# A change to a kernel

A Trainium2 kernel in raw Bass. Each change is traced through the code before it is run; then its result is given, and at the end why.

## The inputs

From the reference program:

~~~python
D_MODEL = 1024
BATCH = 1
SEQ = 256
DEPTH = 2
GRID_W = 64
CTX_LEN = 256
EPS = 1e-6
A_HEADS = 4
A_HEAD_DIM = 128
A_WIDTH = A_HEADS * A_HEAD_DIM
SHORT_CONV_W = 5
DELTA_CHUNK = 64
B_Q_HEADS = 8
B_KV_HEADS = 2
B_HEAD_DIM = 64
B_GROUP = B_Q_HEADS // B_KV_HEADS
B_WIDTH = B_Q_HEADS * B_HEAD_DIM
B_KV_WIDTH = B_KV_HEADS * B_HEAD_DIM
ROPE_AXIS_PAIRS = B_HEAD_DIM // 4
ROPE_THETA = 10000.0
Q_BLOCK = 128
OFF_Z_A = 3 * A_WIDTH
OFF_BA_A = OFF_Z_A + A_WIDTH
OFF_Q_B = OFF_BA_A + 4 * A_HEADS
OFF_K_B = OFF_Q_B + B_WIDTH
OFF_V_B = OFF_K_B + B_KV_WIDTH
HYB_IN_WIDTH = OFF_V_B + B_KV_WIDTH
MIX_WIDTH = A_WIDTH + B_WIDTH
CONF_WIDTH = D_MODEL
CONF_KERNEL = 31
FFN_HIDDEN = ((8 * D_MODEL + 3 * 256 - 1) // (3 * 256)) * 256
N_EVEN = (DEPTH + 1) // 2
N_ODD = DEPTH // 2
F32 = jnp.float32
DEPTH_2 = 1
CHUNK = 64
S5_WIDTH = 512
S5_GROUP = 16
S5_GROUPS = S5_WIDTH // S5_GROUP
S5_STATE = 64
CONV_WIDTH = 512
CONV_K = 3
ATTN_HEADS = 8
HEAD_DIM = 64
N_BRANCH = 3
def setup_inputs(seed=0):
    out = dict(first_inputs(seed))
    for name, value in second_inputs(seed + 1).items():
        if name != "x":
            out[name + "_2"] = value
    return out
def setup_inputs(seed=0):
    import zlib
    import numpy as np
    out = dict(_drawn_inputs(seed))
    spreads = {}
    factors = {'hyb_out_norm': 9.218,
     'hyb_q_norm': 8.0,
     'hyb_k_norm': 8.0,
     'conf_b_in': 6.629,
     'conf_dw_b': 4.382,
     'conf_ln_b': 7.177,
     'conf_b_out': 4.943,
     'b_gate_2': 8.0,
     's5_a_re_2': 64.0,
     's5_a_im_2': 34.496,
     's5_log_dt_2': 37.712,
     's5_b_re_2': 46.912,
     's5_b_im_2': 48.6,
     's5_c_re_2': 48.84,
     's5_c_im_2': 48.08}
    for name, (base, spread) in spreads.items():
        noise = np.random.default_rng([zlib.crc32(name.encode()), seed]).standard_normal(out[name].shape)
        drawn = base * np.exp(spread * noise) if base else spread * noise
        out[name] = __import__('jax').numpy.asarray(drawn.astype(out[name].dtype))
    for name, factor in factors.items():
        out[name] = (out[name] * factor).astype(out[name].dtype)
    return out
~~~

## The kernel

This version passes the check below. Parts that the changes do not touch are left out, as marked.

~~~python
from contextlib import ExitStack
import numpy as np
import concourse.bass as bass
from concourse import mybir
F32 = mybir.dt.float32
BF16 = mybir.dt.bfloat16
ALU = mybir.AluOpType
ACT = mybir.ActivationFunctionType
AXX = mybir.AxisListType.X
P = 128
D = 1024
T = 256
KT = D // P
TT = T // P
# ... lines 15 to 20 left out
FFN_H = 2816
NF = FFN_H // P
NF2 = 4 * D // P
HYB_T = 1296
HYB_TC = HYB_T // 4
CTX_T = 272
V2C = 260
BIG = 1.0e30
LEVELS = 7
S5T = 16
HALF_PI = float(np.pi / 2)
PI = float(np.float32(np.pi))
# ... lines 33 to 52 stand in the diff
    ("conf_ln_g", 8), ("conf_ln_b", 8), ("hyb_conv", 12 * CONV_A), ("g_pre_mix_2", 8),
# ... lines 54 to 61 left out
def offsets(table):
    at, out = 0, {}
# ... lines 64 to 67 left out
COL_AT, NCOLS = offsets(COLS)
ROW_AT, NROWS = offsets(ROWS)
# ... lines 70 to 97 left out
        self.engine, self.sem, self.n = engine, sem, 0
    def mark(self, ins):
        self.n += 1
        ins.then_inc(self.sem, 1)
    def sync(self):
        self.engine.wait_ge(self.sem, self.n)
# ... lines 104 to 115 left out
USE = {}
def take_y(name):
    before = BANKS.n[4:7]
    USE[name] = BANKS.take(7), before
# ... lines 120 to 135 left out
for _l in range(1, LEVELS):
# ... lines 137 to 187 left out
USE["row", 5] = BANKS.turn(2, (2, 3))
# ... lines 189 to 217 stand in the diff
def build(nc, w, cols_in, rows_in, consts_in, b_out_in, c_bd_in, glu_in, b_in, x_in, ctx_in, out):
    ctx = ExitStack()
    with ctx:
        def sb(name, n, dt=F32):
            return ctx.enter_context(nc.sbuf_tensor(name, [P, n], dt))
        def sem(name):
            return ctx.enter_context(nc.semaphore(name))
        def view(t, at, *dims):
            n = int(np.prod(dims))
            v = t[:, at:at + n]
            if len(dims) == 2:
                return v.rearrange("p (a b) -> p a b", a=dims[0])
            if len(dims) == 3:
                return v.rearrange("p (a b c) -> p a b c", a=dims[0], b=dims[1])
            return v
        def bc_in(ap, n):
            return ap.unsqueeze(2).to_broadcast([ap.shape[0], ap.shape[1], n])
        def bc_out(ap, n):
            return ap.unsqueeze(1).to_broadcast([ap.shape[0], n, ap.shape[1]])
# ... lines 237 to 241 left out
        aT_t = sb("aT", KT * 2 * T)
        aT = view(aT_t, 0, KT, 2 * T)
# ... lines 244 to 248 left out
        arena = sb("arena", 16384)
        tok_t = sb("tok", TT * (HYB_T - 512) + TT * CTX_T)
        z_t = sb("z", TT * 512)
        o_t = sb("o", 1024)
        yT_t = sb("yT", KT * T)
# ... lines 254 to 256 left out
        cond = sb("cond", 16)
        mod_t = sb("mod", 2 * 96)
# ... lines 259 to 263 left out
        psum = ctx.enter_context(nc.psum_tensor("psum", [P, 8 * 512], F32))
        def bank(use):
            b = use[0] if isinstance(use, tuple) else use
            return psum[:, 512 * b:512 * b + 512]
        Y = psum[:, 2048:4096].rearrange("p (t n) -> p t n", t=TT)
        def slot(c):
            s = c % SLOTS
            return ring[:, s * SLOT:(s + 1) * SLOT]
        def col(name):
            at, n = COL_AT[name]
            return cols[:, at:at + n]
        def row(name):
            at, n = ROW_AT[name]
            return rows[:, at:at + n]
# ... lines 278 to 283 stand in the diff
        sin_t = const("sin").rearrange("p (t n) -> p t n", t=TT)
# ... lines 285 to 309 left out
        X = view(arena, 0, 8, 512)
        XT = view(arena, 4096, 8, 512)
# ... lines 312 to 340 left out
        cu = view(arena, 0, KT, T + CONF_K - 1)
        cc = view(arena, 2304, KT, T)
# ... lines 343 to 349 stand in the diff
        bank_free = [sem(f"bank_free{b}") for b in range(8)]
# ... lines 351 to 356 stand in the diff
        mod_ready = sem("mod_ready")
# ... lines 358 to 375 left out
        ln_sd, ln_x, conf_out = sem("ln_sd"), sem("ln_x"), sem("conf_out")
# ... lines 377 to 383 stand in the diff
        fa_mx, fa_exp, fa_norm, fa_half = sem("fa_mx"), sem("fa_exp"), sem("fa_norm"), sem("fa_half")
        gates_ready, merged = sem("gates_ready"), sem("merged")
        uT, q2T, k2T = (view(arena, 1024 * n, 4, T) for n in range(3))
        v2 = view(arena, 3072, TT, 2 * V2C)
# ... lines 388 to 392 left out
        bbd = view(arena, 7208, 2, 4, P)
# ... lines 394 to 400 left out
        etab = view(rowbc, 0, 2, 2, T)
        s5_m1, s5_m2 = diag[:, 0:512], diag[:, 512:1024]
        s5_wt, s5_zt = nrm_t[:, 0:512], nrm_t[:, 512:1024]
        s5_n1, s5_n2 = nrm_t[:, 1024:1536], nrm_t[:, 1536:2048]
        s_ri = view(z_t, 0, 2, 2, T)
# ... lines 406 to 426 left out
        def wait_full(eng, use):
            eng.wait_ge(bank_full[use[0]], use[1] + 1)
        def wait_read(eng, use):
            eng.wait_ge(bank_free[use[0]], use[1] + 1)
        def filled(ins, use):
            ins.then_inc(bank_full[use[0]], 1)
        def freed(ins, use):
# ... lines 434 to 467 stand in the diff
            sp.wait_ge(stored, 16 * TT)
        @block.tensor
        def _(pe):
            mm = nc.tensor.matmul
            def wait_ring(c, i=0):
                pe.wait_ge(ring_ready[c % SLOTS], 16 * (c // SLOTS + 1) + 16 * i)
# ... lines 474 to 478 left out
            def norm(i):
                pe.wait_ge(norm_x, 2 * (i + 1))
                src = ybuf if i == 0 else nrm
                for kp, use in enumerate(USE[f"norm{i}"]):
                    transposes(use, [src[:, t, k * P:(k + 1) * P]
                                     for k in (2 * kp, 2 * kp + 1) for t in range(TT)])
# ... lines 485 to 501 stand in the diff
                              weights[:, k * P:(k + 1) * P], rhs(k), start=(k == 0), stop=(k == KT - 1))
                return last
# ... lines 504 to 508 left out
            def wait_y(p):
# ... lines 510 to 512 left out
                for q, count in enumerate(before):
                    if count:
                        pe.wait_ge(bank_free[4 + q], count)
            def out_rows(c0, lhs, p, wait=None, bias=False):
# ... lines 517 to 522 left out
                for c in range(4):
                    wait_ring(c0 + c)
                    for kk in range(2):
# ... lines 526 to 528 left out
                        for t in range(TT):
                            for half in range(2):
                                at = kk * D + half * 512
# ... lines 532 to 538 left out
            def ffn(name, n, p, gated):
                c0, uses, at_out = FIRST[name], USE[name], (2 if gated else 1) * D
# ... lines 541 to 555 left out
                def block_out(c, use, parity, i=0, stop=False):
# ... lines 557 to 564 left out
                    else:
                        last.then_inc(ring_used, 1)
# ... lines 567 to 571 left out
                with pe.Fori(0, turns) as i:
                    for q in range(SLOTS):
                        j = 2 + q
                        block_in(c0 + j, uses[j], i)
                        block_out(c0 + j - 1, uses[j - 1], (j - 1) % 2, i)
                for j in range(2 + SLOTS * turns, n):
# ... lines 578 to 610 stand in the diff
            transposes(USE["att_qk"][2], [kctx[:, 0, :], kctx[:, 1, :], rot_a[:, 0, 512:640], rot_a[:, 1, 512:640]])
# ... lines 612 to 651 left out
            for n in range(6):
                wait_read(pe, USE["to_tok"][n])
                src = ktok[:, n, :] if n < 4 else qtok[:, n - 4, :]
# ... lines 655 to 911 left out
        def _(act):
# ... lines 913 to 921 left out
            def norm_stats(i):
                src = ybuf if i == 0 else h
                for t in range(TT):
                    if i == 0:
                        act.wait_ge(ctx_loaded, 16)
                    elif i == 1:
                        act.wait_ge(x_loaded, 16)
                    else:
                        act.wait_ge(h_ready, 2 * (i - 2) + t + 1)
                    fn(nrm[:, t, :], src[:, t, :], ACT.Square,
                       accum_out=nss[:, 2 * i + t:2 * i + t + 1]).then_inc(norm_ss, 1)
                act.wait_ge(norm_ms, i + 1)
                fn(nsd[:, 2 * i:2 * i + 2], nms[:, 2 * i:2 * i + 2], ACT.Sqrt).then_inc(norm_sd, 1)
            def norm_evac(i):
                at = T if i == 0 else 0
                for kp in (1, 3):
                    use = USE[f"norm{i}"][kp]
                    wait_full(act, use)
                    for j in range(2):
                        k = 2 * kp + j
                        last = fn(aT[:, k, at:at + T], bank(use)[:, j * T:(j + 1) * T], ACT.Identity,
                                  scale=ngain[:, i, k:k + 1], bias=nshift[:, i, k:k + 1])
                    freed(last, use)
            def row_copy(p):
                for half, use in enumerate(USE["row", p]):
                    wait_full(act, use)
                    freed(fn(rowbc[:, half * 512:half * 512 + 512], bank(use), ACT.Copy), use)
            def post_stats(p):
                use = USE["y", p][0]
                wait_full(act, use)
                for t in range(TT):
                    fn(ybuf[:, t, :], Y[:, t, :], ACT.Square,
                       accum_out=pss[:, 2 * p + t:2 * p + t + 1]).then_inc(post_ss, 1)
                act.wait_ge(post_ms, p + 1)
                fn(psd[:, 2 * p:2 * p + 2], pms[:, 2 * p:2 * p + 2], ACT.Sqrt).then_inc(post_sd, 1)
            def ffn(name, n, func, stage):
                uses = USE[name]
                def one(j, i=0):
                    act.wait_ge(bank_full[uses[j][0]], uses[j][1] + 1 + i)
                    if j >= 2:
                        act.wait_ge(bank_free[uses[j - 2][0]], uses[j - 2][1] + 1 + i)
                    fn(sg[:, j % 2, :], bank(uses[j])[:, 0:T], func).then_inc(act_on, 1)
                for j in range(2):
                    one(j)
                turns = (n - 2) // SLOTS
                with act.Fori(0, turns) as i:
                    for q in range(SLOTS):
                        one(2 + q, i)
                for j in range(2 + SLOTS * turns, n):
                    one(j)
# ... lines 972 to 1056 left out
            for n, use in enumerate(USE["to_feat"]):
                wait_full(act, use)
                dst = kT[:, n // 2, :, (n % 2) * P:(n % 2 + 1) * P] if n < 4 else qT[:, :, (n - 4) * P:(n - 3) * P]
# ... lines 1060 to 1085 left out
            row_copy(0)
            post_stats(0)
# ... lines 1088 to 1093 stand in the diff
            norm_stats(3)
            norm_evac(3)
            for c in range(8):
                use = USE["conf_i"][c]
                wait_full(act, use)
                if c >= 2:
                    wait_read(act, USE["conf_i"][c - 2])
                fn(csig[:, c % 2, :], bank(use)[:, T:2 * T], ACT.Sigmoid,
                   bias=col("conf_b_in")[:, 8 + c:9 + c]).then_inc(csig_ready, 1)
            for k in range(KT):
                act.wait_ge(ln_x, k + 1)
                fn(csq[:, k, :], cc[:, k, :], ACT.Square).then_inc(csq_done, 1)
            wait_read(act, USE["ln"][1])
            fn(crs, crs, ACT.Sqrt).then_inc(ln_sd, 1)
            for k in range(KT):
# ... lines 1109 to 1134 stand in the diff
            act.wait_ge(half_ready, 1)
            act.wait_ge(s5_arg, 1)
            fn(sin_h, phi, ACT.Sin, scale=PI).then_inc(s5_trig, 1)
            fn(cos_h, s5_b, ACT.Sin, scale=-PI, bias=halfpi[:, :]).then_inc(s5_trig, 1)
# ... lines 1139 to 1144 stand in the diff
            def rest():
                for b, use in enumerate(USE["in_b"]):
# ... lines 1147 to 1167 left out
            for n in range(NATT + 5):
                if n < NATT:
# ... lines 1170 to 1174 left out
                    width = (t + 1) * P
# ... lines 1176 to 1196 left out
            wait_read(act, USE["in_g"][23])
# ... lines 1198 to 1207 left out
        def _(dve):
            v = nc.vector
# ... lines 1210 to 1221 stand in the diff
                if layer == 0:
                    todo.append((0, 0, "g_mix_pre", 1))
# ... lines 1224 to 1228 left out
                if layer == 0:
# ... lines 1230 to 1232 left out
                    for p, name in ((4, "g_post_mix_2"), (5, "g_post_mlp_2")):
# ... lines 1234 to 1239 stand in the diff
                dve.wait_ge(norm_ss, 2 * (i + 1))
                mean_eps(nms[:, 2 * i:2 * i + 2], nss[:, 2 * i:2 * i + 2], D).then_inc(norm_ms, 1)
                dve.wait_ge(norm_sd, i + 1)
                ch(v.reciprocal(nrs[:, 2 * i:2 * i + 2], nsd[:, 2 * i:2 * i + 2]))
                src, dst = (ybuf, ybuf) if i == 0 else (h, nrm)
                if i == 1:
                    dve.wait_ge(x_loaded, 16)
                for t in range(TT):
                    ts(dst[:, t, :], src[:, t, :], nrs[:, 2 * i + t:2 * i + t + 1], None, ALU.mult).then_inc(norm_x, 1)
            def norm_evac(i):
                at = T if i == 0 else 0
                for kp in (0, 2):
                    use = USE[f"norm{i}"][kp]
                    wait_full(dve, use)
                    for j in range(2):
                        k = 2 * kp + j
                        last = ts(aT[:, k, at:at + T], bank(use)[:, j * T:(j + 1) * T],
                                  ngain[:, i, k:k + 1], nshift[:, i, k:k + 1], ALU.mult, ALU.add)
                    freed(last, use)
            def row_diag(p):
                if p:
                    wait_full(dve, USE["row", p - 1][1])
                tt(view(diag, 0, KT, P), bc_out(ident, KT), bc_in(pcol[:, p, :], P), ALU.mult).then_inc(diag_ready, 1)
            def post(p):
# ... lines 1264 to 1270 left out
                for t in range(TT):
# ... lines 1272 to 1277 left out
                    tt(h[:, t, :], h[:, t, :], ybuf[:, t, :], ALU.add).then_inc(h_ready, 1)
            def ffn(name, n, base, second):
                uses, used = USE[name], used_before(name)
                def one(j, i=0):
                    dve.wait_ge(act_on, base + j + 1 + SLOTS * i)
                    if j >= 2:
                        dve.wait_ge(ring_used, used + j - 1 + SLOTS * i)
                    freed(tt(hT[:, j % 2, :], sg[:, j % 2, :], bank(uses[j])[:, second:second + T], ALU.mult), uses[j])
                for j in range(2):
                    one(j)
                turns = (n - 2) // SLOTS
                with dve.Fori(0, turns) as i:
                    for q in range(SLOTS):
                        one(2 + q, i)
                for j in range(2 + SLOTS * turns, n):
# ... lines 1293 to 1298 stand in the diff
            norm_scale(1)
# ... lines 1300 to 1305 stand in the diff
                for b in range(4 * grp, 4 * grp + 4):
                    wait_read(dve, USE["hyb_f"][b])
                    ch.mark(ts(cv[:, b, 0:n, :], cin[:, b, 0:n, 0:T], taps[:, b, 0:1], None, ALU.mult))
                for k in range(1, CONV_A):
                    ch.sync()
                    for b in range(4 * grp, 4 * grp + 4):
                        last = stt(cv[:, b, 0:n, :], cin[:, b, 0:n, k:k + T], taps[:, b, k:k + 1], cv[:, b, 0:n, :], ALU.mult, ALU.add)
# ... lines 1313 to 1318 stand in the diff
            ch.sync()
# ... lines 1320 to 1323 left out
            def att_scale(n):
                wait_read(dve, USE["att_s"][n])
                ch(v.reciprocal(att_inv[:, n:n + 1], att_sum[:, n:n + 1]))
                ts(att_p[:, n % 3, :], att_p[:, n % 3, :], att_inv[:, n:n + 1], None, ALU.mult).then_inc(att_norm, 1)
            for n in range(NATT):
# ... lines 1329 to 1331 left out
                ts(att_max[:, n:n + 1], att_max[:, n:n + 1], -(AHD ** -0.5), None, ALU.mult).then_inc(att_mx, 1)
# ... lines 1333 to 1343 left out
            for n in range(6):
                use = USE["to_tok"][n]
                dst = ktok[:, n, :] if n < 4 else qtok[:, n - 4, :]
# ... lines 1347 to 1476 left out
            for k in range(KT):
                tt(cc[:, k, :], cc[:, k, :], crs, ALU.subtract).then_inc(ln_x, 1)
            use = USE["ln"][1]
            wait_full(dve, use)
            freed(mean_eps(crs, bank(use)[:, 0:T], D), use)
            dve.wait_ge(ln_sd, 1)
# ... lines 1483 to 1496 stand in the diff
            tt(s5_a, lam_re, dt, ALU.mult).then_inc(s5_par, 1)
# ... lines 1498 to 1506 left out
            stt(s5_b, phi, -1.0, phi, ALU.mult, ALU.max).then_inc(s5_arg, 1)
# ... lines 1508 to 1550 left out
            ch.mark(tt(hg(w1), hg(bi), bc_in(co_im, 16), ALU.mult))
# ... lines 1552 to 1558 stand in the diff
                    dst = bbd[r, part, :, :].rearrange("p a (q g e) -> p (a q) g e", q=4, g=2)[:, :, g2, :]
                    ch.mark(tt(dst, hg(x)[r], hg(y)[r], op))
            dve.wait_ge(s5_trig, 4)
            f2, f3 = trig_tmp[:, 2, :], trig_tmp[:, 3, :]
            ch.mark(stt(small_trig[:, 1, :, :].rearrange("p i t -> p (i t)"), f2, 2.0, f3, ALU.mult, ALU.mult))
# ... lines 1564 to 1569 stand in the diff
            stt(lf_a, lf_z, -1.0, lf_z, ALU.mult, ALU.max).then_inc(logf_in, 1)
            dve.wait_ge(logf_sp, 1)
            stt(logf, lf_z, 0.0, lf_a, ALU.min, ALU.subtract).then_inc(logf_ready, 1)
# ... lines 1573 to 1576 left out
            for n in range(4):
# ... lines 1578 to 1580 left out
                tt(quad(cdiag[:, n % 2, :]), bc_out(ident, 4), bc_in(cumq[:, kt, h0:h0 + 4], P), ALU.mult).then_inc(cdiag_ready, 1)
# ... lines 1582 to 1586 left out
                freed(tt(ck1[:, h0:h0 + 4, kt * P:(kt + 1) * P], b3, bc_in(cumq[:, 1, h0:h0 + 4], P), ALU.subtract), use)
            for i in range(S5T):
# ... lines 1589 to 1614 stand in the diff
# ... lines 1615 to 1620 left out
            def fa_scale(n):
                width = (n % 2 + 1) * P
                dve.wait_ge(fa_exp, n + 1)
                ch(v.reciprocal(fa_inv[:, n:n + 1], fa_sum[:, n:n + 1]))
                ts(fa_p[:, n % 3, 0:width], fa_p[:, n % 3, 0:width], fa_inv[:, n:n + 1], None, ALU.mult).then_inc(fa_norm, 1)
            dve.wait_ge(masked, 4)
            for n in range(NATT):
                a, t = n // 2, n % 2
                width = (t + 1) * P
# ... lines 1630 to 1636 left out
                ch(v.reduce_max(fa_max[:, n:n + 1], fa_p[:, n % 3, 0:width], axis=AXX))
                ts(fa_max[:, n:n + 1], fa_max[:, n:n + 1], -1.0, None, ALU.mult).then_inc(fa_mx, 1)
# ... lines 1639 to 1644 stand in the diff
            for b in range(4):
# ... lines 1646 to 1678 left out
        def _(pool):
            gp = nc.gpsimd
# ... lines 1681 to 1691 left out
            for st in range(4):
                src = ptok[:, st, 768:784] if st < 2 else pctx[:, st - 2, 256:272]
# ... lines 1694 to 1743 left out
            for level in range(1, LEVELS):
                for n in range(8):
                    if level > 1:
                        wait_full(pool, USE["q", level - 1][n])
                    tt(quad(BP[:, n, :]), quad(UT[:, n, :]), bc_out(levels[:, n // 4, level, :], NH), ALU.mult).then_inc(blocks_ready, 1)
            wait_full(pool, USE["q", LEVELS - 1][7])
            for s in range(3):
                for d in range(2):
                    st = ORDER[d][s]
                    if s:
                        wait_full(pool, USE["ds", s - 1, d])
                    tt(quad(kt_st[:, d, :]), quad(ktok[:, st, :]), bc_in(etail[:, st, 4 * d:4 * d + 4], P), ALU.mult).then_inc(ktail_ready, 1)
# ... lines 1756 to 1766 stand in the diff
                kt, h0 = n // 2, 4 * (n % 2)
# ... lines 1768 to 1778 stand in the diff
                    ch.mark(tt(grid(etmp[:, 1, :]), bc_in(y[0], 16), bc_out(y[1], 16), ALU.mult))
                    ch.sync()
                    last = tt(etab[:, i % 2, out_at, :], etmp[:, 0, :], etmp[:, 1, :], op)
# ... lines 1782 to 1802 stand in the diff
        nb = wt.shape[1] // P
        x = wt.reshape(KT, P, nb, P).transpose(2, 1, 0, 3).reshape(nb // per, per, P, D)
        return x.transpose(0, 2, 1, 3).reshape(nb // per, P, per * D)
# ... lines 1806 to 1808 left out
    def by_columns(wt, width):
        n = wt.shape[1] // width
        return wt.reshape(KT, P, n, width).transpose(2, 1, 0, 3).reshape(n, P, KT * width)
    def cols_of(x):
# ... lines 1813 to 1819 stand in the diff
# ... lines 1820 to 1839 left out
    cond = np.stack([cols_of(a["c"][0]), cols_of(a["c_ctx"])], 2).reshape(P, 16)
# ... lines 1841 to 1884 left out
    at = {k: nc.dram_tensor(f"in_{k}", x.shape, F32, kind="ExternalInput").ap() for k, x in arrays.items()}
# ... lines 1886 to 1890 left out
~~~

## The check

Each version is built for the chip and then run in the instruction-level simulator with its race detector on. The run must end, and the outputs must be finite and agree with the reference within bounds. A version can fail by a data race, a semaphore race, a deadlock, NaN or inf, wrong values, a read of memory that it has not written, or a refusal by the build. The simulator fills memory that was never written with NaN and refuses most reads of bytes that still belong to an earlier tile.

## Change 1, to the kernel above

~~~diff
--- before.py
+++ after.py
@@ -33,20 +33,27 @@
 TWO_PI = float(2 * np.pi)
 TWO_PI_PARTS = [6.28125, 0.0019350051879882812, float(2 * np.pi - 6.28125 - 0.0019350051879882812)]
 ROUND = 12582912.0
+MOD_C = 384
+NMOD = 6 * D // MOD_C
+MOD_CTX = 6
+MOD0_PE = (0, 2, 4, 9, 13)
+SUMS = {key: n for n, key in enumerate([(0, j) for j in range(NMOD) if j not in MOD0_PE]
+                                       + [(1, j) for j in range(NMOD)])}
 STREAM = [
-    ("mod0", 16, 3072), ("hyb_f", 4, 3072), ("hyb_t", 4, 8 * HYB_TC), ("mod1", 16, 3072),
+    ("mod0", NMOD, 8 * MOD_C), ("hyb_f", 4, 3072), ("hyb_t", 4, 8 * HYB_TC), ("mod1", NMOD, 8 * MOD_C),
     ("hyb_o", 4, 2048), ("ffn0", NF, 3072), ("conf_i", 8, 2048), ("conf_o", 4, 2048),
     ("ffn1", NF, 3072), ("in_a", 4, 3072), ("in_v", 2, 8 * V2C), ("in_b", 4, 3072),
     ("in_g", 8, 3072), ("branch", 4, 3072), ("out2", 4, 2048), ("ff", NF2, 2048),
 ]
 SLOTS = 4
 SLOT = 3072
-FIRST = {}
-_n = 0
-for _name, _chunks, _ in STREAM:
-    FIRST[_name] = _n
-    _n += _chunks
-CHUNKS = _n
+MIXED = ("hyb_f", "hyb_t", "mod1")
+ORDERED = [("mod0", _j) for _j in range(NMOD)]
+for _j in range(8):
+    ORDERED += [("hyb_f", _j) if _j < 4 else ("hyb_t", _j - 4), ("mod1", 2 * _j), ("mod1", 2 * _j + 1)]
+ORDERED += [(_name, _j) for _name, _chunks, _ in STREAM[4:] for _j in range(_chunks)]
+CHUNK = {key: _n for _n, key in enumerate(ORDERED)}
+FIRST = {_name: CHUNK[_name, 0] for _name, _, _ in STREAM}
 COLS = [
     ("cond", 16), ("b_mod", 96), ("g_mix_pre", 16), ("g_mix_post", 16), ("g_ffn_pre", 16),
     ("g_ffn_post", 16), ("conf_b_in", 16), ("conf_dw_w", 8 * CONF_K), ("conf_dw_b", 8),
@@ -189,29 +196,32 @@
 USE["ff"] = BANKS.turn(NF2)
 take_y(("y", 5))
 DONE = []
+CHUNKS_OF = {_name: _chunks for _name, _chunks, _ in STREAM}
 _used = 0
-for _name, _chunks, _ in STREAM:
-    for _j in range(_chunks):
-        if _name in ("hyb_f", "in_a", "in_b", "in_g"):
-            _u = USE[_name][3 * _j + 2]
-        elif _name == "hyb_t":
-            _u = USE[_name][9 if _j == 3 else 2 * _j + 1]
-        elif _name == "in_v":
-            _u = USE[_name][2 * _j + 1]
-        elif _name == "conf_i":
-            _u = USE[_name][_j]
-        elif _name == "branch":
-            _u = USE[_name][4 * _j + 3]
-        elif not _name.startswith("mod") and _j == _chunks - 1:
-            _u = USE["y", {"hyb_o": 0, "ffn0": 1, "conf_o": 2, "ffn1": 3, "out2": 4, "ff": 5}[_name]][0]
-        else:
-            _u = None
-        if _u is None:
-            _used += 1
-            DONE.append(("used", _used))
-        else:
-            DONE.append((_u[0], _u[1] + 1))
-MOD_DONE = [DONE[FIRST[f"mod{_l}"] + 15][1] for _l in range(2)]
+for _name, _j in ORDERED:
+    _chunks = CHUNKS_OF[_name]
+    if _name in ("mod0", "mod1") and (int(_name[3]), _j) in SUMS:
+        DONE.append(("sums", SUMS[int(_name[3]), _j] + 1))
+        continue
+    if _name in ("hyb_f", "in_a", "in_b", "in_g"):
+        _u = USE[_name][3 * _j + 2]
+    elif _name == "hyb_t":
+        _u = USE[_name][9 if _j == 3 else 2 * _j + 1]
+    elif _name == "in_v":
+        _u = USE[_name][2 * _j + 1]
+    elif _name == "conf_i":
+        _u = USE[_name][_j]
+    elif _name == "branch":
+        _u = USE[_name][4 * _j + 3]
+    elif _j == _chunks - 1:
+        _u = USE["y", {"hyb_o": 0, "ffn0": 1, "conf_o": 2, "ffn1": 3, "out2": 4, "ff": 5}[_name]][0]
+    else:
+        _u = None
+    if _u is None:
+        _used += 1
+        DONE.append(("used", _used))
+    else:
+        DONE.append((_u[0], _u[1] + 1))
 def used_before(name):
     return max([n for s, n in DONE[:FIRST[name]] if s == "used"], default=0)
 ORDER = ((2, 3, 0, 1), (3, 2, 1, 0))
@@ -278,6 +288,7 @@
         def const(name):
             at, n = CONST_AT[name]
             return consts[:, at:at + n]
+        macs, macs_ctx = view(yT_t, 0, 4, MOD_C), view(z_t, 0, 2, MOD_C)
         ident, ones = const("ident"), const("ones")
         levels = const("levels").rearrange("p (d l n) -> p d l n", d=2, l=LEVELS)
         cos_t = const("cos").rearrange("p (t n) -> p t n", t=TT)
@@ -343,7 +354,7 @@
         csq = view(arena, 4352, KT, T)
         csig = view(arena, 6400, 2, T)
         crs = arena[:, 6912:6912 + T]
-        cout = view(arena, 7424, KT, T)
+        cout = csq
         ring_ready = [sem(f"ring_ready{s}") for s in range(SLOTS)]
         ring_used = sem("ring_used")
         bank_full = [sem(f"bank_full{b}") for b in range(8)]
@@ -351,6 +362,9 @@
         x_loaded, ctx_loaded = sem("x_loaded"), sem("ctx_loaded")
         cols_loaded, consts_loaded = sem("cols_loaded"), sem("consts_loaded")
         rows_loaded, late_loaded, brow_loaded = sem("rows_loaded"), sem("late_loaded"), sem("brow_loaded")
+        sums_ready = sem("sums_ready")
+        mac = sem("mac")
+        mod_mm = sem("mod_mm")
         cond_ready = sem("cond_ready")
         zeros_ready = sem("zeros_ready")
         margins = sem("margins")
@@ -377,7 +391,7 @@
         s5_par, s5_mag, s5_arg, s5_trig = sem("s5_par"), sem("s5_mag"), sem("s5_arg"), sem("s5_trig")
         bbar_ready, logf_in, logf_sp, logf_ready = sem("bbar_ready"), sem("logf_in"), sem("logf_sp"), sem("logf_ready")
         cdiag_ready, s5_tab, masked = sem("cdiag_ready"), sem("s5_tab"), sem("masked")
-        s5_w, s5_z, s5_n = sem("s5_w"), sem("s5_z"), sem("s5_n")
+        s5_n = sem("s5_n")
         s5_state, s5_part = sem("s5_state"), sem("s5_part")
         gelu_done, ya_done, yb_done = sem("gelu_done"), sem("ya_done"), sem("yb_done")
         half_ready = sem("half_ready")
@@ -434,34 +448,40 @@
             ins.then_inc(bank_free[use[0]], 1)
         @block.sync
         def _(sp):
-            for name, n, width in STREAM:
-                c0, src = FIRST[name], w[name]
-                def load(j, i=0):
-                    index = j + i
-                    part = src[j, :, :] if isinstance(i, int) else \
-                        src[bass.ds(index, 1), :, :].rearrange("a p n -> p (a n)")
-                    sp.dma_start(slot(c0 + j)[:, 0:width], part).then_inc(ring_ready[(c0 + j) % SLOTS], 16)
-                def wait_used(j, i=0):
-                    who, count = DONE[c0 + j - SLOTS]
-                    if who == "used":
-                        sp.wait_ge(ring_used, count + SLOTS * i)
+            def load(c, name, j, i=0):
+                width = w[name].shape[2]
+                part = w[name][j, :, :] if isinstance(i, int) else \
+                    w[name][bass.ds(j + i, 1), :, :].rearrange("a p n -> p (a n)")
+                sp.dma_start(slot(c)[:, 0:width], part).then_inc(ring_ready[c % SLOTS], 16)
+            def wait_used(c, i=0):
+                if c >= SLOTS:
+                    who, count = DONE[c - SLOTS]
+                    if who in ("used", "sums"):
+                        sp.wait_ge(ring_used if who == "used" else sums_ready, count + SLOTS * i)
                     else:
                         sp.wait_ge(bank_full[who], count + i)
+            for name, n, _ in STREAM:
+                c0 = FIRST[name]
+                if name in MIXED:
+                    if name == MIXED[0]:
+                        for c in range(c0, FIRST["hyb_o"]):
+                            wait_used(c)
+                            load(c, *ORDERED[c])
+                    continue
                 head = min(n, SLOTS)
                 for j in range(head):
-                    if c0 + j >= SLOTS:
-                        wait_used(j)
-                    load(j)
+                    wait_used(c0 + j)
+                    load(c0 + j, name, j)
                 turns = (n - head) // SLOTS
                 if turns > 1:
                     with sp.Fori(0, turns) as i:
                         for s in range(SLOTS):
-                            wait_used(head + s, i)
-                            load(head + s, SLOTS * i)
+                            wait_used(c0 + head + s, i)
+                            load(c0 + head + s, name, head + s, SLOTS * i)
                     head += turns * SLOTS
                 for j in range(head, n):
-                    wait_used(j)
-                    load(j)
+                    wait_used(c0 + j)
+                    load(c0 + j, name, j)
             for t in range(TT):
                 sp.wait_ge(h_ready, 10 + t + 1)
                 sp.dma_start(out[t * P:(t + 1) * P, :], h[:, t, :]).then_inc(stored, 16)
@@ -485,17 +505,25 @@
             def wait_aT(i):
                 for use in USE[f"norm{i}"]:
                     wait_read(pe, use)
-            def mod(layer):
-                c0 = FIRST[f"mod{layer}"]
-                with pe.Fori(0, 4) as i:
-                    for s in range(SLOTS):
-                        wait_ring(c0 + s, i)
-                        for b in range(3):
-                            for k in range(KT):
-                                last = mm(psum[:, bass.ds(2048 + 1024 + 512 * (1 - layer) + 24 * i + 6 * s + 2 * b, 2)],
-                                          slot(c0 + s)[:, (b * KT + k) * P:(b * KT + k + 1) * P],
-                                          cond[:, 2 * k:2 * k + 2], start=(k == 0), stop=(k == KT - 1))
-                        last.then_inc(ring_used, 1)
+            def mod(layer, j):
+                own = layer == 0 and j in MOD0_PE
+                c = CHUNK[f"mod{layer}", j]
+                if own:
+                    wait_ring(c)
+                else:
+                    n = SUMS[layer, j]
+                    pe.wait_ge(sums_ready, n + 1)
+                for b in range(3):
+                    at = 3584 - 512 * layer + 2 * (3 * j + b)
+                    if own:
+                        for k in range(KT):
+                            last = mm(psum[:, at:at + 2], slot(c)[:, k * MOD_C + b * P:k * MOD_C + (b + 1) * P],
+                                      cond[:, 2 * k:2 * k + 2], start=(k == 0), stop=(k == KT - 1))
+                        continue
+                    if layer == 0 and j < MOD_CTX:
+                        mm(psum[:, at + 1:at + 2], macs_ctx[:, n % 2, b * P:(b + 1) * P], ones[:, 0:1], start=True, stop=True)
+                    last = mm(psum[:, at:at + 1], macs[:, n % 4, b * P:(b + 1) * P], ones[:, 0:1], start=True, stop=True)
+                last.then_inc(ring_used if own else mod_mm, 1)
             def feature_block(use, weights, rhs, out_at=0):
                 for k in range(KT):
                     last = mm(bank(use)[:, out_at:out_at + rhs(k).shape[1]],
@@ -578,33 +606,47 @@
                     block_in(c0 + j, uses[j])
                     block_out(c0 + j - 1, uses[j - 1], (j - 1) % 2)
                 block_out(c0 + n - 1, uses[n - 1], (n - 1) % 2, 0, True)
+            pe.wait_ge(consts_loaded, 16)
             pe.wait_ge(cond_ready, 1)
-            mod(0)
-            pe.wait_ge(consts_loaded, 16)
+            held = []
+            for j in range(NMOD):
+                if j in MOD0_PE:
+                    mod(0, j)
+                else:
+                    held.append(j)
+                if len(held) > 1:
+                    mod(0, held.pop(0))
+            mod(0, held[0])
             norm(0)
             norm(1)
             wait_aT(0)
             wait_aT(1)
             for c in range(4):
-                wait_ring(FIRST["hyb_f"] + c)
+                wait_ring(CHUNK["hyb_f", c])
                 for b in range(3):
                     use = USE["hyb_f"][3 * c + b]
                     wait_free(pe, use)
                     width = 2 * T if 3 * c + b < 8 else T
-                    last = feature_block(use, slot(c)[:, b * D:(b + 1) * D], lambda k: aT[:, k, 0:width])
+                    last = feature_block(use, slot(CHUNK["hyb_f", c])[:, b * D:(b + 1) * D], lambda k: aT[:, k, 0:width])
                     filled(last, use)
+                if c:
+                    mod(1, 2 * c - 2)
+                    mod(1, 2 * c - 1)
             uses = iter(USE["hyb_t"])
             for c in range(4):
-                wait_ring(FIRST["hyb_t"] + c)
+                wait_ring(CHUNK["hyb_t", c])
                 for tile in range(TT if c < 3 else 2 * TT):
                     use = next(uses)
                     wait_free(pe, use)
-                    wt = slot(FIRST["hyb_t"] + c)
+                    wt = slot(CHUNK["hyb_t", c])
                     for k in range(KT):
                         last = mm(bank(use)[:, 0:HYB_TC], aT[:, k, tile * P:(tile + 1) * P],
                                   wt[:, k * HYB_TC:(k + 1) * HYB_TC], start=(k == 0), stop=(k == KT - 1))
                     filled(last, use)
-            mod(1)
+                mod(1, 2 * c + 6)
+                mod(1, 2 * c + 7)
+            mod(1, 14)
+            mod(1, 15)
             pe.wait_ge(att_rope, 1)
             for t in range(TT):
                 transposes(USE["att_qk"][t], [rot_a[:, t, m * P:(m + 1) * P] for m in range(4)])
@@ -1088,6 +1130,9 @@
             norm_stats(2)
             norm_evac(2)
             row_copy(1)
+            act.dma_start(tok_t[:, 1024:2048], c_bd_in).then_inc(late_loaded, 16)
+            act.dma_start(arena[:, 15400:15912], glu_in).then_inc(late_loaded, 16)
+            act.dma_start(arena[:, 12328:12840], b_in).then_inc(late_loaded, 16)
             act.dma_start(brow[0:1, :], b_out_in).then_inc(brow_loaded, 16)
             ffn("ffn0", NF, ACT.Silu, 0)
             post_stats(1)
@@ -1109,26 +1154,6 @@
                 act.wait_ge(csq_ready, k + 1)
                 fn(cout[:, k, :], csq[:, k, :], ACT.Silu, scale=col("conf_ln_g")[:, k:k + 1],
                    bias=col("conf_ln_b")[:, k:k + 1]).then_inc(conf_out, 1)
-            row_copy(2)
-            post_stats(2)
-            norm_stats(4)
-            norm_evac(4)
-            row_copy(3)
-            ffn("ffn1", NF, ACT.Silu, 2)
-            post_stats(3)
-            norm_stats(5)
-            act.dma_start(tok_t[:, 1024:2048], c_bd_in).then_inc(late_loaded, 16)
-            act.dma_start(arena[:, 15400:15912], glu_in).then_inc(late_loaded, 16)
-            act.dma_start(arena[:, 12328:12840], b_in).then_inc(late_loaded, 16)
-            norm_evac(5)
-            for b, use in enumerate(USE["in_a"]):
-                wait_full(act, use)
-                dst = (uT, q2T, k2T)[b // 4][:, b % 4, :]
-                freed(fn(dst, bank(use)[:, 0:T], ACT.Copy), use)
-            for n, use in enumerate(USE["in_v"]):
-                wait_full(act, use)
-                c, t = n // 2, n % 2
-                freed(fn(v2[:, t, c * V2C:(c + 1) * V2C], bank(use)[:, 0:V2C], ACT.Copy), use)
             fn(dt, col("log_dt"), ACT.Exp).then_inc(s5_mag, 1)
             act.wait_ge(s5_par, 1)
             fn(mag, s5_a, ACT.Exp).then_inc(s5_mag, 1)
@@ -1139,6 +1164,23 @@
             act.wait_ge(s5_arg, 2)
             fn(trig_tmp[:, 2, :], trig_tmp[:, 0, :], ACT.Sin, scale=PI).then_inc(s5_trig, 1)
             fn(trig_tmp[:, 3, :], trig_tmp[:, 1, :], ACT.Sin, scale=-PI, bias=halfpi[:, :]).then_inc(s5_trig, 1)
+            row_copy(2)
+            post_stats(2)
+            norm_stats(4)
+            norm_evac(4)
+            row_copy(3)
+            ffn("ffn1", NF, ACT.Silu, 2)
+            post_stats(3)
+            norm_stats(5)
+            norm_evac(5)
+            for b, use in enumerate(USE["in_a"]):
+                wait_full(act, use)
+                dst = (uT, q2T, k2T)[b // 4][:, b % 4, :]
+                freed(fn(dst, bank(use)[:, 0:T], ACT.Copy), use)
+            for n, use in enumerate(USE["in_v"]):
+                wait_full(act, use)
+                c, t = n // 2, n % 2
+                freed(fn(v2[:, t, c * V2C:(c + 1) * V2C], bank(use)[:, 0:V2C], ACT.Copy), use)
             act.wait_ge(logf_in, 1)
             ch(fn(lf_a, lf_a, ACT.Exp, scale=-1.0))
             fn(lf_a, lf_a, ACT.Ln, bias=1.0).then_inc(logf_sp, 1)
@@ -1210,12 +1252,15 @@
             tt, ts, stt = v.tensor_tensor, v.tensor_scalar, v.scalar_tensor_tensor
             ch = Chain(dve, dve_c)
             def mod(layer):
-                dve.wait_ge(ring_used, MOD_DONE[layer])
+                dve.wait_ge(mod_mm, SUMS[layer, NMOD - 1] + 1)
+                if layer == 0:
+                    dve.wait_ge(ring_used, len(MOD0_PE))
                 src = psum[:, 3584 - 512 * layer:3584 - 512 * layer + 96].rearrange("p (n c) -> p n c", c=2)
                 b = col("b_mod")[:, 48 * layer:48 * layer + 48]
                 m = modT[:, layer, :, :]
                 for c in range(2 if layer == 0 else 1):
-                    ch.mark(tt(m[:, :, c], src[:, :, c], b, ALU.add))
+                    n = 16 if c else 48
+                    ch.mark(tt(m[:, 0:n, c], src[:, 0:n, c], b[:, 0:n], ALU.add))
                 ch.sync()
                 gain = lambda name: col(name)[:, KT * layer:KT * layer + KT]
                 todo = [(1 + 2 * layer, 0, "g_mix_pre", 0), (2 + 2 * layer, 24, "g_ffn_pre", 0)]
@@ -1234,6 +1279,32 @@
                         ch.mark(v.tensor_copy(pcol[:, p, :], col(name)))
                 ch.sync()
                 v.memset(vtick[:, :], 0.0).then_inc(mod_ready, 1)
+            def mod_sums(layer, j):
+                c, n = CHUNK[f"mod{layer}", j], SUMS[layer, j]
+                dve.wait_ge(ring_ready[c % SLOTS], 16 * (c // SLOTS + 1))
+                if n >= 4:
+                    dve.wait_ge(mod_mm, n - 3)
+                todo = [(macs[:, n % 4, :], 0, MOD_C)]
+                if layer == 0 and j < MOD_CTX:
+                    todo.insert(0, (macs_ctx[:, n % 2, :], 1, MOD_C))
+                    if n >= 2:
+                        dve.wait_ge(mod_mm, n - 1)
+                for k in range(KT):
+                    for n, (dst, which, width) in enumerate(todo):
+                        part = slot(c)[:, k * MOD_C:(k + 1) * MOD_C]
+                        value = cond[:, 2 * k + which:2 * k + which + 1]
+                        if k == 0:
+                            ins = ts(dst, part, value, None, ALU.mult)
+                        else:
+                            ins = stt(dst, part, value, dst, ALU.mult, ALU.add)
+                        if (k, n) == (KT - 1, len(todo) - 1):
+                            ins.then_inc(sums_ready, 1)
+                        else:
+                            ins.then_inc(mac, 1)
+                            mac_n[0] += 1
+                    if k < KT - 1:
+                        dve.wait_ge(mac, mac_n[0])
+            mac_n = [0]
             def mean_eps(out, src, n):
                 return ts(out, src, 1.0 / n, EPS, ALU.mult, ALU.add)
             def norm_scale(i):
@@ -1293,6 +1364,10 @@
                     one(j)
             v.memset(zeros[:, :], 0.0).then_inc(zeros_ready, 1)
             dve.wait_ge(cols_loaded, 16)
+            dve.wait_ge(cond_ready, 1)
+            for j in range(NMOD):
+                if (0, j) in SUMS:
+                    mod_sums(0, j)
             mod(0)
             dve.wait_ge(ctx_loaded, 16)
             norm_scale(0)
@@ -1300,6 +1375,8 @@
             dve.wait_ge(consts_loaded, 16)
             norm_evac(0)
             norm_evac(1)
+            for j in range(8):
+                mod_sums(1, j)
             taps = col("hyb_conv").rearrange("p (b k) -> p b k", k=CONV_A)
             for grp in range(3):
                 n = 2 if grp < 2 else 1
@@ -1313,6 +1390,10 @@
                         if k < CONV_A - 1:
                             ch.mark(last)
                 last.then_inc(conv_done, 1)
+                for j in range(8 + 2 * grp, 10 + 2 * grp):
+                    mod_sums(1, j)
+            for j in range(14, NMOD):
+                mod_sums(1, j)
             dve.wait_ge(att_sq_ready, 4)
             ch.mark(v.reduce_sum(att_ss[:, 0:20], att_sq[:, 0:1280].rearrange("p (a b) -> p a b", b=AHD), axis=AXX))
             ch.mark(v.reduce_sum(att_ss[:, 20:24], att_sq[:, 1280:1536].rearrange("p (a b) -> p a b", b=AHD), axis=AXX))
@@ -1483,14 +1564,6 @@
             ch(v.reciprocal(crs, crs))
             for k in range(KT):
                 tt(csq[:, k, :], cc[:, k, :], crs, ALU.mult).then_inc(csq_ready, 1)
-            post(2)
-            norm_scale(4)
-            norm_evac(4)
-            row_diag(3)
-            ffn("ffn1", NF, NF, T)
-            post(3)
-            norm_scale(5)
-            norm_evac(5)
             dve.wait_ge(s5_mag, 1)
             ch(ts(lam_re, col("a_re"), -1e-4, None, ALU.min))
             ch.mark(tt(theta, col("a_im"), dt, ALU.mult))
@@ -1552,7 +1625,7 @@
             ch.mark(tt(hg(w2), hg(bi), bc_in(co_re, 16), ALU.mult))
             ch.mark(tt(hg(w3), hg(br), bc_in(co_im, 16), ALU.mult))
             ch.sync()
-            dve.wait_ge(margins, 3)
+            dve.wait_ge(margins, 2)
             for g2 in range(2):
                 r = slice(64 * g2, 64 * g2 + 64)
                 for part, (x, y, op) in enumerate(((w0, w1, ALU.subtract), (w2, w3, ALU.add))):
@@ -1564,6 +1637,14 @@
             ch(stt(small_trig[:, 0, :, :].rearrange("p i t -> p (i t)"), f2, -2.0, f2, ALU.mult, ALU.mult))
             ch(ts(small_trig[:, 0, :, :], small_trig[:, 0, :, :], 1.0, None, ALU.add))
             v.memset(vtick[:, :], 0.0).then_inc(bbar_ready, 1)
+            post(2)
+            norm_scale(4)
+            norm_evac(4)
+            row_diag(3)
+            ffn("ffn1", NF, NF, T)
+            post(3)
+            norm_scale(5)
+            norm_evac(5)
             for use in USE["in_v"][2:4]:
                 wait_read(dve, use)
             ch(tt(lf_z, v2[:, :, 512:520], bc_out(row("b_f"), TT), ALU.add))
@@ -1589,26 +1670,30 @@
                 use = USE["s5_u"][i]
                 dve.wait_ge(s5_tab, i + 1)
                 if i:
-                    dve.wait_ge(s5_w, i)
+                    dve.wait_ge(s5_state, i)
                 wait_full(dve, use)
                 two = lambda x: x.rearrange("p (c t) -> p c t", c=2)
                 ch.mark(tt(two(s5_m1), two(bank(use)), bc_out(etab[:, i % 2, 0, :], 2), ALU.mult))
                 freed(tt(two(s5_m2), two(bank(use)), bc_out(etab[:, i % 2, 1, :], 2), ALU.mult), use)
-                dve.wait_ge(s5_w, i + 1)
-                if i:
-                    dve.wait_ge(s5_n, i)
+                ch.sync()
+                wait_read(dve, use)
+                ch.mark(tt(s5_wt[:, 0:T], s5_m1[:, 0:T], s5_m2[:, T:2 * T], ALU.add))
+                ch(tt(s5_wt[:, T:2 * T], s5_m1[:, T:2 * T], s5_m2[:, 0:T], ALU.subtract))
                 r = mag[:, i:i + 1].to_broadcast([P, T])
                 for part in range(2):
-                    last = v.tensor_tensor_scan(s5_zt[:, part * T:(part + 1) * T], r, s5_wt[:, part * T:(part + 1) * T],
-                                                0.0, ALU.mult, ALU.add)
-                last.then_inc(s5_z, 1)
+                    ch.mark(v.tensor_tensor_scan(s5_zt[:, part * T:(part + 1) * T], r, s5_wt[:, part * T:(part + 1) * T],
+                                                 0.0, ALU.mult, ALU.add))
+                ch.sync()
+                ch.mark(tt(two(s5_n1), two(s5_zt), bc_out(etab[:, i % 2, 0, :], 2), ALU.mult))
+                tt(two(s5_n2), two(s5_zt), bc_out(etab[:, i % 2, 1, :], 2), ALU.mult).then_inc(s5_n, 1)
+                ch.sync()
                 dve.wait_ge(s5_n, i + 1)
                 if i >= 2:
                     if (i - 2) % 4 == 3:
                         wait_full(dve, USE["s5_y"][(i - 2) // 4])
                     else:
                         dve.wait_ge(s5_part, (i - 2) + 1 - (i - 2) // 4)
-                tt(s_ri[:, i % 2, 0, :], s5_n1[:, 0:T], s5_n2[:, T:2 * T], ALU.subtract)
+                ch.mark(tt(s_ri[:, i % 2, 0, :], s5_n1[:, 0:T], s5_n2[:, T:2 * T], ALU.subtract))
                 stt(s_ri[:, i % 2, 1, :], s5_n1[:, T:2 * T], -1.0, s5_n2[:, 0:T], ALU.mult, ALU.subtract).then_inc(s5_state, 1)
                 if i % 4 == 3:
                     blk = i // 4
@@ -1639,6 +1724,7 @@
                 if n:
                     fa_scale(n - 1)
             fa_scale(NATT - 1)
+            dve.wait_ge(margins, 3)
             for use in USE["in_b"]:
                 wait_read(dve, use)
             cw = col("conv_w_2").rearrange("p (b k) -> p b k", k=3)
@@ -1756,11 +1842,11 @@
             pool.wait_ge(h_ready, 4)
             ch.mark(gp.memset(cu[:, :, 0:15], 0.0))
             ch.mark(gp.memset(cu[:, :, T + 15:T + 30], 0.0))
+            ch.mark(gp.memset(bbd.rearrange("p a b c -> p (a b c)"), 0.0))
             ch.sync()
             gp.memset(tick[:, :], 0.0).then_inc(margins, 1)
             pool.wait_ge(h_ready, 6)
             ch.mark(gp.memset(cin2[:, :, 0:2], 0.0))
-            ch.mark(gp.memset(bbd.rearrange("p a b c -> p (a b c)"), 0.0))
             ch.sync()
             gp.memset(tick[:, :], 0.0).then_inc(margins, 1)
             for n in range(4):
@@ -1768,11 +1854,12 @@
                 wait_read(pool, USE["cum_k"][n])
                 dst = ck1[:, h0:h0 + 4, P:2 * P] if kt else ck0[:, h0:h0 + 4, :]
                 tt(dst, dst, bc_out(const("neg_b"), 4), ALU.subtract).then_inc(masked, 1)
-            pool.wait_ge(bbar_ready, 1)
             def tables(i):
                 grid = lambda x: x.rearrange("p (a b) -> p a b", a=16)
                 c_b, c_a = (small_trig[:, 0, i, at:at + 16] for at in (0, 16))
                 s_b, s_a = (small_trig[:, 1, i, at:at + 16] for at in (0, 16))
+                if i:
+                    pool.wait_ge(s5_tab, i)
                 for out_at, (x, y, op) in enumerate((((c_a, c_b), (s_a, s_b), ALU.subtract),
                                                      ((s_a, c_b), (c_a, s_b), ALU.add))):
                     ch.mark(tt(grid(etmp[:, 0, :]), bc_in(x[0], 16), bc_out(x[1], 16), ALU.mult))
@@ -1782,21 +1869,10 @@
                     if out_at == 0:
                         ch(last)
                 last.then_inc(s5_tab, 1)
-            tables(0)
             for i in range(S5T):
-                wait_read(pool, USE["s5_u"][i])
-                if i:
-                    pool.wait_ge(s5_z, i)
-                tt(s5_wt[:, 0:T], s5_m1[:, 0:T], s5_m2[:, T:2 * T], ALU.add)
-                tt(s5_wt[:, T:2 * T], s5_m1[:, T:2 * T], s5_m2[:, 0:T], ALU.subtract).then_inc(s5_w, 1)
-                if i + 1 < S5T:
-                    tables(i + 1)
-                pool.wait_ge(s5_z, i + 1)
-                if i:
-                    pool.wait_ge(s5_state, i)
-                two = lambda x: x.rearrange("p (c t) -> p c t", c=2)
-                tt(two(s5_n1), two(s5_zt), bc_out(etab[:, i % 2, 0, :], 2), ALU.mult)
-                tt(two(s5_n2), two(s5_zt), bc_out(etab[:, i % 2, 1, :], 2), ALU.mult).then_inc(s5_n, 1)
+                if i >= 2:
+                    pool.wait_ge(s5_n, i - 1)
+                tables(i)
 def lay_out(inputs):
     a = {k: np.asarray(x) for k, x in inputs.items()}
     def stationary(wt, per):
@@ -1813,7 +1889,7 @@
         return x.reshape(-1, P).T
     w = {}
     for layer in range(2):
-        w[f"mod{layer}"] = stationary(a["w_mod"][layer], 3)
+        w[f"mod{layer}"] = by_columns(a["w_mod"][layer], MOD_C)
         wi, wo = a["w_ffn_in"][layer], a["w_ffn_out"][layer]
         w[f"ffn{layer}"] = np.concatenate(
             [stationary(wi[:, :FFN_H], 1), stationary(wi[:, FFN_H:], 1), moving(wo, 1)], 2)
~~~

### Trace

1. Diff in order, no judgement.
 - Constants: `MOD_C = 384`, `NMOD` = 6·1024/384 = 16, `MOD0_PE`, `SUMS`; `mod0`/`mod1` chunks are 8·384 = 3072 wide. `ORDERED`/`CHUNK` interleave `mod1` with `hyb_f`/`hyb_t`.
 - `DONE` gains a third kind, `("sums", n)`; `MOD_DONE` goes.
 - `macs` (4×384) views `yT_t`, `macs_ctx` (2×384) views `z_t`; `cout = csq`.
 - Semaphores `sums_ready`, `mac`, `mod_mm` are added; `s5_w`, `s5_z` go.
 - SP loader is rewritten: `load`, `wait_used`, the `MIXED` branch, the `Fori`.
 - PE `mod(layer, j)` has two forms, writing PSUM bank 7 (layer 0) or bank 6 (layer 1); calls are spread through hyb.
 - ACT: three late DMAs and the S5 parameters move earlier.
 - DVE: `mod`, new `mod_sums`, S5 parameters moved earlier, `margins` thresholds, S5 loop takes Pool's work.
 - Pool: `bbd` memset earlier, `bbar_ready` wait removed, loop reduced to `tables`.
 - Host: `by_columns` layout for mod weights.

2. Constants. `SUMS` for layer 0 lists j = 1, 3, 5, 6, 7, 8, 10, 11, 12, 14, 15 as n = 0..10; layer 1 gives n = 11..26. `DONE` for `mod0`, chunk by chunk:
 - 0 used 1; 1 sums 1; 2 used 2; 3 sums 2;
 - 4 used 3; 5 sums 3; 6 sums 4; 7 sums 5;
 - 8 sums 6; 9 used 4; 10 sums 7; 11 sums 8;
 - 12 sums 9; 13 used 5; 14 sums 10; 15 sums 11.
 The pattern does not repeat with period 4.

3. Views. `macs` needs 1536 of the 2048 columns of `yT_t`, `macs_ctx` 768 of the 1024 of `z_t`. `macs_ctx` is used only for layer 0 with j < 6, ahead of `norm(0)` on PE. Both fit. No SBUF tensor grows here.

4. Layout against use. `by_columns` puts element (k, column) of chunk j at `k * 384 + column`. PE reads `k * MOD_C + b * P`, DVE reads `k * MOD_C:(k + 1) * MOD_C`. They agree. The old `3 * j + b` block numbering is kept: 3·15+2 = 47, so the output ends at column 96 of its bank.

5. `mod_sums` operands. `ts` and `stt` read `slot(c)` and a [P,1] scalar from `cond`, and write `macs`, all SBUF on VectorE. The inner `for n, ...` rebinds `n`, but `macs[:, n % 4, :]` and `n - 1` were evaluated before it. The read-after-write on `dst` between k steps is guarded by `dve.wait_ge(mac, mac_n[0])`; the Trainium skill says such a same-engine dependency needs a wait, and it is present. The last op of a chunk increments `sums_ready`, and PE waits `n + 1`. Reuse of a `macs` slot waits `mod_mm >= n - 3`; at n = 4 that is 1, the matmul of n = 0. Closed.

6. PE order for layer 0. `held` works thus: mod 0; hold 1; mod 2; hold 3 and do mod 1; mod 4; hold 5 and do mod 3; hold 6, mod 5; hold 7, mod 6; hold 8, mod 7; then mod 9 (own); and so on. `ring_used` is incremented only by the own chunks 0, 2, 4, 9, 13 until the later FFN and output code. It is therefore 1, 2, 3, 4, 5 after those five.

7. SP loader for `mod0`. The name is not in `MIXED` = ("hyb_f", "hyb_t", "mod1"), so it takes the general path. `head = min(16, 4)` = 4, and the loads of chunks 0..3 have no wait, since `c >= SLOTS` is false. `turns = (16 - 4) // 4` = 3, greater than 1, so `with sp.Fori(0, turns) as i:` runs with `wait_used(c0 + head + s, i)`. Here c = 4 + s is fixed at build, so `DONE[c - SLOTS]` is `DONE[s]` on every turn, and the threshold is `count + SLOTS * i`.

8. Trips by hand.
 - i = 0: chunk 4 waits `ring_used >= 1`, 5 waits `sums_ready >= 1`, 6 waits `ring_used >= 2`, 7 waits `sums_ready >= 2`. All are met from chunks 0..3.
 - i = 1: chunk 8 goes to slot 0, whose occupant is chunk 4, so step 2 asks for `ring_used >= 3`. The emitted wait is `ring_used >= 1 + 4·1` = 5.
 - i = 2: chunk 12 would wait `ring_used >= 9`, more than the five `mod0` increments in all.
 Question: can `ring_used` reach 5 while chunk 8 is not loaded?

9. Following the three queues from that state, with chunks 0..7 loaded. DVE runs `mod_sums` for 1, 3, 5, 6, 7 (n = 0..4), so `sums_ready` reaches 5. It then takes j = 8: c = 8, `ring_ready[0] >= 16 * (8 // 4 + 1)` = 48, while slot 0 has received loads of chunks 0 and 4 only, 32. DVE stops there. PE does 0, 2, 1, 4, 3, 5, 6, 7, leaving `ring_used` = 3, then reaches mod 9, whose `wait_ring` needs chunk 9. SP issues it after chunk 8, so PE stops. SP waits for 5 with 3 in the semaphore, and the two missing increments belong to chunks 9 and 13, both behind SP's own wait.

10. Could another increment help? The remaining `ring_used` increments are in `ffn`, whose `block_out` comes after `mod(0, ...)` and the whole hyb part on PE, and in output phases behind the same point. Could the `Fori` index scale differently? The unchanged `ffn` uses `SLOTS * i` for counts and the new `load(..., SLOTS * i)` steps four chunks a turn, so i steps by one. No escape shows; the cycle SP → PE → SP is complete.

11. Remaining places, briefly. Pool's lost `bbar_ready` wait: Pool waits `cum_k` reads, which DVE frees after the `small_trig` writes and their `ch`. `s5_n` at i − 1 guards `etab[i % 2]`, and `s5_tab` covers `etmp`. `margins` 2 now covers `bbd`, whose memset moved under the first two-step tick; the thresholds match the printed part. The `("sums", ...)` waits in the `MIXED` branch use exact counts with i = 0. None of these is reached.

12. Weighing. Nothing before the second loop turn looks faulty: SP's first trip, the `mod_sums` chain and the PE matmuls are ordered. On every schedule SP then demands `ring_used >= 5` with at most 3 attainable, since the counts of used and sums chunks do not rise by four a turn as the loop's arithmetic assumes. The forecast is a hang in the `mod0` load, before any output is stored.

Verdict before the run: it deadlocks (chance of passing: 3 in 100).

### Result

The version deadlocked.

~~~text
DeadlockException: Deadlock detected!
simulate(): machine quiescent with 46 timeline(s) still parked — deadlock:
  core 0 I-4190: parked on SemWait { wait: SyncWait { sync_type: semaphore, id: 136, ant_name: Some("norm_ms"), wait_mode: sem_ge_imm, wait_value: Some(1), wait_reg: None }, receive_overhead_ns: 8 }
  core 0 I-526: parked on SemWait { wait: SyncWait { sync_type: semaphore, id: 101, ant_name: Some("ring_ready1"), wait_mode: sem_ge_imm, wait_value: Some(48), wait_reg: None }, receive_overhead_ns: 29 }
  core 0 I-5304: parked on SemWait { wait: SyncWait { sync_type: semaphore, id: 100, ant_name: Some("ring_ready0"), wait_mode: sem_ge_imm, wait_value: Some(48), wait_reg: None }, receive_overhead_ns: 11 }
[cut]
~~~

## Trying a fix

Steps 8 and 9 found it: the waits for 48 on `ring_ready0` and `ring_ready1` are those of chunks 8 and 9; the message is cut. SP must use each chunk's own `DONE` entry; adding `mod0` to `MIXED` reuses the existing unrolled path. Other printed loops keep period four.

~~~diff
--- before.py
+++ after.py
@@ -48,5 +48,5 @@
 SLOTS = 4
 SLOT = 3072
-MIXED = ("hyb_f", "hyb_t", "mod1")
+MIXED = ("mod0", "hyb_f", "hyb_t", "mod1")
 ORDERED = [("mod0", _j) for _j in range(NMOD)]
 for _j in range(8):
~~~

SP now loads from chunk 0 up to `hyb_o` unrolled, so chunk 8 waits `ring_used >= 3` and chunk 12 waits `sums_ready >= 6`, both attainable from loaded chunks. `ORDERED` gives the matching names and indices. The FFN loops keep their consecutive counts. The risk is a second fault that the hang hid, in the interleaved `mod1` banks or the moved S5 buffers, whose allocation is partly left out. A pass is likelier than not. Chance of passing: 83 in 100.

The patched version passed the check.

The run confirms that the hang is gone and that nothing behind it fails the check; the patched version was not run on a chip. The patch cures the fault: from chunk 4 on, each `mod0` load now waits the exact count in `DONE[c - SLOTS]`, the entry of the chunk that last held its slot, not the chunk's own entry as the try put it. It adds no order; it gives up only the rolled form of the `mod0` load loop and keeps the split between PE and DVE. No printed line shows another place to mend.

## Why change 1 failed

In `sp.Fori(0, turns)` the entry `DONE[c - SLOTS]` is fixed at build and `SLOTS * i` is added to its count. That gives the exact count only if each slot's done mark stays on one semaphore and its count rises by four per turn. The rule comes from the code.

The earlier kernel had the same loop, but every `mod0` chunk counted on `ring_used`, one step per chunk, and that protected it.

An unreachable count would hang a chip too, as the Trainium skill's page on debugging hangs lists unsatisfiable waits.

The trace in hindsight. The forecast of the trace was right. Steps 7 to 9 decided it and hold when recounted. Step 11 leans on left-out lines: the `cum_k` loop's `use` and the earlier `margins` increment are not printed, and the "first two-step tick" needs the latter to match thresholds 2 and 3. The patched version keeps the same S5, Pool and `margins` lines and passes, which settles those doubts in the simulator only. The trace named no second fault, and the run showed none.

To carry over. When chunks of a rolled load loop change which semaphore marks them done, check that each slot's done mark stays on one semaphore and that its count still rises by the loop's fixed step, by listing the true semaphore and count for every turn.
